# A change to a kernel

A Trainium2 kernel in Tile. Each change is traced through the code before it is run; then its result is given, and at the end why.

## The inputs

From the reference program:

~~~python
D_MODEL = 1024
BATCH = 1
SEQ = 1024
DEPTH = 1
DEC_BATCH = 1
DEC_SEQ = 1024
PAST_LEN = 128
N_META = 16
GRID_W = 64
HEAD_DIM = 64
N_Q_HEADS = 8
N_KV_HEADS = 2
ATTN_WIDTH = N_Q_HEADS * HEAD_DIM
KV_WIDTH = N_KV_HEADS * HEAD_DIM
LRU_WIDTH = D_MODEL - ATTN_WIDTH
LRU_BLOCKS = 8
LRU_BLOCK_W = LRU_WIDTH // LRU_BLOCKS
IN_WIDTH = ATTN_WIDTH + 2 * KV_WIDTH + 2 * LRU_WIDTH
CONV_W = 4
CONV_LEFT = 2
LRU_C = 8.0
ROPE_AXIS_DIM = HEAD_DIM // 2
ROPE_THETA = 10000.0
Q_BLOCK = 128
FFN_HIDDEN = -(-8 * D_MODEL // (3 * 256)) * 256
EPS = 1e-6
kernel_name = "hymba_griffin_axial_gqa_encoder"
_drawn_inputs = setup_inputs
def setup_inputs(seed: int = 0) -> dict:
    key = jax.random.key(seed)
    ks = jax.random.split(key, 24)
    f32 = jnp.float32
    nrm = lambda k, shape, scale: scale * jax.random.normal(k, shape, f32)
    gain = lambda k, shape: 1.0 + 0.02 * jax.random.normal(k, shape, f32)
    u = jax.random.uniform(ks[14], (DEPTH, 2, LRU_WIDTH), f32, minval=0.9, maxval=0.999)
    s = u ** (1.0 / LRU_C)
    lru_lam = jnp.log(s) - jnp.log1p(-s)
    return {
        "x_prompt": jax.random.normal(ks[0], (BATCH, SEQ, D_MODEL), f32),
        "x_sample": jax.random.normal(ks[1], (DEC_BATCH, DEC_SEQ, D_MODEL), f32),
        "meta_tokens": nrm(ks[2], (N_META, D_MODEL), 1.0),
        "norm_mix_g": gain(ks[3], (DEPTH, D_MODEL)),
        "w_in": nrm(ks[4], (DEPTH, D_MODEL, IN_WIDTH), D_MODEL ** -0.5),
        "q_norm_g": gain(ks[5], (DEPTH, HEAD_DIM)),
        "k_norm_g": gain(ks[6], (DEPTH, HEAD_DIM)),
        "conv_w": nrm(ks[7], (DEPTH, CONV_W, LRU_WIDTH), CONV_W ** -0.5),
        "conv_b": nrm(ks[8], (DEPTH, LRU_WIDTH), 0.01),
        "lru_w_a": nrm(ks[9], (DEPTH, 2, LRU_BLOCKS, LRU_BLOCK_W, LRU_BLOCK_W), LRU_BLOCK_W ** -0.5),
        "lru_b_a": nrm(ks[10], (DEPTH, 2, LRU_WIDTH), 0.01),
        "lru_w_x": nrm(ks[11], (DEPTH, 2, LRU_BLOCKS, LRU_BLOCK_W, LRU_BLOCK_W), LRU_BLOCK_W ** -0.5),
        "lru_b_x": nrm(ks[12], (DEPTH, 2, LRU_WIDTH), 0.01),
        "lru_lam": lru_lam,
        "attn_out_g": gain(ks[15], (DEPTH, ATTN_WIDTH)),
        "lru_out_g": gain(ks[16], (DEPTH, LRU_WIDTH)),
        "w_out": nrm(ks[17], (DEPTH, D_MODEL, D_MODEL), D_MODEL ** -0.5),
        "norm_ffn_g": gain(ks[18], (DEPTH, D_MODEL)),
        "w_gate_up": nrm(ks[19], (DEPTH, D_MODEL, 2 * FFN_HIDDEN), D_MODEL ** -0.5),
        "w_down": nrm(ks[20], (DEPTH, FFN_HIDDEN, D_MODEL), FFN_HIDDEN ** -0.5),
        "final_norm_g": gain(ks[21], (D_MODEL,)),
    }
def setup_inputs(seed=0):
    import zlib
    import numpy as np
    out = dict(_drawn_inputs(seed))
    spreads = {}
    factors = {'q_norm_g': 4.66,
     'k_norm_g': 4.675,
     'lru_b_a': 21.95,
     'lru_b_x': 8.0,
     'attn_out_g': 14.993,
     'lru_out_g': 15.025,
     'norm_ffn_g': 5.18,
     'final_norm_g': 7.489}
    for name, (base, spread) in spreads.items():
        noise = np.random.default_rng([zlib.crc32(name.encode()), seed]).standard_normal(out[name].shape)
        drawn = base * np.exp(spread * noise) if base else spread * noise
        out[name] = __import__('jax').numpy.asarray(drawn.astype(out[name].dtype))
    for name, factor in factors.items():
        out[name] = (out[name] * factor).astype(out[name].dtype)
    return out
~~~

## The kernel

This version passes the check below. Parts that the changes do not touch are left out, as marked.

~~~python
from contextlib import ExitStack
import concourse.bass as bass
import concourse.tile as tile
from concourse import mybir
from concourse._compat import with_exitstack
from concourse.masks import make_identity
F32 = mybir.dt.float32
F32R = mybir.dt.float32r
AF = mybir.ActivationFunctionType
ALU = mybir.AluOpType
AX = mybir.AxisListType
PSUM = bass.MemoryType.PSUM
P = 128
D = 1024
KD = D // P
NT = 1024
TT = NT // P
# ... lines 18 to 20 left out
NH = 8
NKV = 2
LW = 512
CT = LW // P
# ... lines 25 to 39 left out
class Engine:
# ... lines 41 to 59 left out
    def __getattr__(self, op):
        fn = getattr(self.eng, op)
        def emit(*args, **kw):
# ... lines 63 to 68 left out
            ins = [a for a in aps if not any(a is o for o in aps[:1])]
# ... lines 70 to 101 left out
class Plan:
# ... lines 103 to 107 left out
        self.tiles = {}
        self.slots = {}
        self.last = {}
        self.bufs = {"rope_sm": 1, "_sm_": 4, "_ps_g_": 5, "_ps_d_": 3}
    @staticmethod
    def key(ap):
        dims = list(ap.ap)
        lo = ap.offset % dims[0][0] if dims[0][0] else ap.offset
        hi = lo + 1
# ... lines 117 to 155 left out
    def done(self, ins, outs, end):
# ... lines 157 to 174 left out
    def spawn(self, g, wait=0.0):
        self.tasks.append([self.now + wait, g])
        return g
# ... lines 178 to 195 left out
    def wait_for(self, cond):
        while not cond():
            self.idle()
# ... lines 199 to 204 left out
def hymba_kernel(ctx, tc, ins, outs, dbg=None):
# ... lines 206 to 210 left out
    spawn, tick, live, wait_for, finish, drain = (
        plan.spawn, plan.tick, plan.live, plan.wait_for, plan.finish, plan.drain)
    sb = ctx.enter_context(tc.tile_pool(name="sb", bufs=1))
    ctx.enter_context(tc.manual_schedule())
    def slot(tag, shape, dt=F32, name=None):
        return sb.tile(shape, dt, tag=tag, name=name or tag)
    def fv(ap):
        return ap.bitcast(F32)
    def dump(name, ap):
        if dbg is not None and name in dbg:
# ... lines 221 to 228 left out
    sm = ctx.enter_context(tc.tile_pool(name="sm", bufs=4))
# ... lines 230 to 240 left out
    g_att = sb.tile([P, CT], F32, name="g_att")
# ... lines 242 to 244 left out
    def bcast_rows(ap, n=P):
        return ap[None, :].to_broadcast([n, ap.shape[0]])
# ... lines 247 to 291 left out
        ab, e, t, t2, acc, mx = (w(i) for i in range(6))
# ... lines 293 to 315 left out
    class WStream:
# ... lines 317 to 333 left out
        def split(self, hi=None, lo=None):
# ... lines 335 to 339 left out
            hi = slot(f"wh{i % 2}", [P, 4, 256], F32R, name="whi") if hi is None else hi
            lo = slot(f"wl{i % 2}", [P, 4, 256], F32R, name="wlo") if lo is None else lo
# ... lines 342 to 364 left out
    def chain(*gs):
        for g in gs:
            yield from g
    S_Q = [f"s{i}" for i in range(4)]
    S_Z = [f"s{i}" for i in range(4, 8)]
    S_K, S_C, S_CH, S_CL, S_XIN, S_GW, S_GR = (f"s{i}" for i in range(10, 17))
    w_in = ins["w_in"][0]
    w_out = ins["w_out"][0]
    def norm_task(src, dst, g_b, n):
        ss = sm.tile([P, 1], F32, tag="ss", name="ss")
        act.activation(dst[:n], src[:n], AF.Square, accum_out=ss[:n])
        yield
        r = rstd(ss[:n], n, D)
        yield
        dve.scalar_tensor_tensor(dst[:n], src[:n], r[:n], g_b[:n], ALU.mult, ALU.mult)
    def trans_half(mk, xn, xs, c0, n, hf):
# ... lines 381 to 384 left out
        hi, lo = xs[hf][:, :, c0:c0 + n], xs[2 + hf][:, :, c0:c0 + n]
# ... lines 386 to 390 left out
        T.x = ins["x"][b]
        kv = [[(slice(0, 256), wcols(w_in, kh, 512, 256))] for kh in range(2)]
        items = []
        for ct in range(CT):
# ... lines 395 to 403 left out
        T.ws = WStream(items, lambda i: pool if i >= (4 if b else 2) else dve, True)
        T.xa, T.xb = (("XH0", "XL0"), ("XH1", "XL1"))[::1 if b == 0 else -1]
        T.xs = [None] * 4
        T.g = sm.tile([P, D], F32, tag="rope", name="gmix", bufs=1)
        T.xt = {}
        T.xn = {}
# ... lines 410 to 414 left out
        T.xt[t] = slot(XT_TAGS[t % 4], [P, D], name="xt")
        sync.dma_start(out=T.xt[t], in_=T.x[t * P:(t + 1) * P, :])
    def xnorm(T, t):
        T.xn[t] = slot(XN_TAGS[t % 4], [P, D], name="xn")
# ... lines 419 to 421 left out
    def xload_all(T, ts):
        for t in ts:
# ... lines 424 to 427 left out
            else:
                T.xn[t] = slot((S_CH, S_CL, "s2", "s3", None, None, S_XIN, S_GW)[t], [P, D], name="xn")
            sync.dma_start(out=T.xn[t], in_=T.x[t * P:(t + 1) * P, :])
    def xnorm_all(T, ts, mk):
        for t in ts:
            ss = sm.tile([P, 2], F32, tag="ssf", name="ssx")
            for hf in range(2):
                act.activation(mk([P, 512], "jk"), T.xn[t][:, hf * 512:hf * 512 + 512], AF.Square,
                               accum_out=ss[:, hf:hf + 1])
            yield
            pool.tensor_tensor(ss[:, 0:1], ss[:, 0:1], ss[:, 1:2], ALU.add)
            r = rstd(ss[:, 0:1], P, D)
# ... lines 440 to 442 left out
            T.xdone.add(t)
    def xtrans_all(T, hf, ts, mk, gap):
        for t in ts:
            while t not in T.xdone:
# ... lines 447 to 449 left out
    def p1(T, b):
        T.st = ExitStack()
        ps = T.ps = T.st.enter_context(tc.tile_pool(name="ps", bufs=1, space=PSUM))
        st = ExitStack()
        ps_a = st.enter_context(tc.tile_pool(name="ps_a", bufs=1, space=PSUM))
        T.tset, T.ti = (0, 1, 2), 0
# ... lines 456 to 466 left out
        T.bank, T.bank_t = bank, bank_t
# ... lines 468 to 470 left out
        ktok = slot(S_K, [P, TT, P], name="ktok")
        vst = slot("V", [P, TT, NKV, P], F32R, name="vst")
        qtok = []
        def norm_rope(ps, dst, C, S, nt, H, tmp, prev, done):
            n = nt * H * HD
            while live(*prev):
                yield
            xnn, sq = tmp(n)
            act.activation(sq.rearrange("p (t d) -> p t d", t=nt), ps, AF.Square)
            yield
            ss = sm.tile([P, nt * H], F32, tag=f"ssh{nt * H}", name="ssh")
            dve.tensor_reduce(ss.rearrange("p (t h) -> p t h", t=nt), sq.rearrange("p (t h d) -> p t h d", t=nt, d=HD),
                              AX.X, ALU.add)
# ... lines 484 to 491 left out
            done.append(1)
            while b == 0 and not T.rope_k:
# ... lines 494 to 510 left out
            dve.tensor_tensor(dst, dst, sq.rearrange("p (t d) -> p t d", t=nt), ALU.add)
            done.append(2)
# ... lines 513 to 522 left out
        def q_rope(qc, t, tmp):
            dst = qtok[t // 2][:, :, qc * 256:qc * 256 + 256]
            yield from norm_rope(dst, dst, ropeC["q"][:, t:t + 2, :], ropeS["q"][:, t:t + 2, :], 2, 4,
                                 tmp, [], r_done[(qc, t)])
        def q_ropes():
            while (0, 0) not in r_done or b == 0 and live(rp):
                yield
            yield from q_rope(0, 0, rope_tmp(lambda: slot(S_GR, [P, D], name="ropet")))
            while live(*lru_tasks):
                yield
            for qc, t in ((1, 0), (0, 2), (1, 2), (0, 4), (1, 4), (0, 6), (1, 6)):
                while (qc, t) not in r_done:
                    yield
                yield from q_rope(qc, t, rope_tmp(lambda: sm.tile([P, D], F32, tag="rope", name="ropet", bufs=1)))
                yield ROPE_GAP
        def kv_post(ps, t, nt, tmp, prev):
# ... lines 539 to 541 left out
            dve.tensor_tensor(vst[:, t:t + nt, :, HD:P], vs, fv(vst[:, t:t + nt, :, 0:HD]), ALU.subtract)
            yield from norm_rope(ps[:, :, 0:128], ktok[:, t:t + nt, :], ropeC["k"][:, t:t + nt, :],
                                 ropeS["k"][:, t:t + nt, :], nt, NKV, tmp, prev,
                                 r_done.setdefault(t, []))
        def kv_meta_post(kp):
# ... lines 547 to 549 left out
            dve.tensor_tensor(vmeta[:, :, HD:P], vs, fv(vmeta[:, :, 0:HD]), ALU.subtract)
            tmp = slot(S_Q[3], [P, 512], name="ropem")[:NM, 0:256]
            act.copy(tmp[:, 128:256], kp[:, 0:128])
            act.activation(tmp[:, 0:128], tmp[:, 128:256], AF.Square)
            yield
            ss = sm.tile([P, NKV], F32, tag="ssh2", name="ssh")
            dve.tensor_reduce(ss[:NM], tmp[:, 0:128].rearrange("p (h d) -> p h d", d=HD), AX.X, ALU.add)
# ... lines 557 to 571 left out
        def q_mm(qc, wbase, order, ready):
            banks = []
            for kh in range(2):
                wh, wl = ws.take(wbase + kh)
                for t in range(TT):
                    i = t // 2
                    if kh == 0 and t % 2 == 0:
                        ready(order[i])
                        banks.append(bank(order[i], [P, 2, 256], "qp"))
                    tok_half(banks[i][:, t % 2, :], NM + t * P, P, wh, wl, kh,
                             kh == 0 and t % 2 == 0, kh == 1 and t % 2 == 1)
                    if t % 2 == 1 and kh == 1:
                        if not qtok:
                            wait_for(lambda: CT - 1 in live_g)
                            qtok.extend(slot(S_Q[i], [P, 2, 512], name=f"qtok{i}") for i in range(4))
                        spawn(q_post(banks[i], t - 1, qc))
# ... lines 588 to 595 left out
        def xin_of(ct):
            if ct == len(xins) and ct < 2:
                xin = slot(("s0", S_XIN)[ct], [P, L + 4], name="xin")
                pool.memset(xin[:, 0:2], 0.0)
                pool.memset(xin[:, L + 2:L + 3], 0.0)
                xins.append(xin)
                css.append(slot(("s1", S_C)[ct], [P, L], name="c"))
            return xins[ct % 2]
        def lru_buffers():
# ... lines 605 to 608 left out
            gwr = B_["gwr"] = slot(S_GR, [P, 4, P], name="gwr")
# ... lines 610 to 612 left out
            B_["gwt"] = slot(S_GW, [P, 2, 4, P], F32R, name="gwt")
            gw_load(0)
        def gw_load(ct):
            for e in range(2):
                for i, nm in enumerate(("lru_w_a", "lru_w_x")):
                    sync.dma_start(
                        out=B_["gwr"][e * 64:(e + 1) * 64, 2 * i:2 * i + 2, e * 64:(e + 1) * 64],
                        in_=ins[nm][0, :, 2 * ct + e].rearrange("d i j -> i d j"))
        def gate_task(ct, d, c0, c1):
# ... lines 622 to 626 left out
            else:
                tr = ltr[cnt[0] % (5 if ct < CT - 1 else 3)]
                cnt[0] += 1
            a, v, w_ = la[:, o:o + n], lv[:, o:o + n], lw[:, o:o + n]
            for i, (dst, hb) in enumerate(((tr, hb_a), (v, hb_x))):
                while next_t() > 0.1:
# ... lines 633 to 640 left out
            dve.scalar_tensor_tensor(v, v, 1.0, css[ct % 2][:, c0:c1], ALU.add, ALU.mult)
# ... lines 642 to 644 left out
            dve.scalar_tensor_tensor(w_, w_, 1.0, tr, ALU.add, ALU.mult)
        def conv_task(ct):
            xin, cs = xins[ct % 2], css[ct % 2]
            dve.tensor_scalar(cs, xin[:, 0:L], convw[:, ct, 0:1], convb[:, ct:ct + 1], ALU.mult, ALU.add)
            dve.scalar_tensor_tensor(cs, xin[:, 1:1 + L], convw[:, ct, 1:2], cs, ALU.mult, ALU.add)
            yield
            dve.scalar_tensor_tensor(cs, xin[:, 2:2 + L], convw[:, ct, 2:3], cs, ALU.mult, ALU.add)
            dve.scalar_tensor_tensor(cs, xin[:, 3:3 + L], convw[:, ct, 3:4], cs, ALU.mult, ALU.add)
# ... lines 653 to 655 left out
        def lru_task(ct):
            while b == 0 and live(lr):
                yield
            live_c[ct] = spawn(conv_task(ct))
            while live(live_c[ct]) or T.n_g < ct:
                yield
            if ct == 0:
                while T.n_mm < 1 or b == 1 and live(T.after):
# ... lines 664 to 670 left out
            dve.tensor_tensor(gwt[:, 1], gwr, fv(gwt[:, 0]), ALU.subtract)
            if ct + 1 < CT:
                gw_load(ct + 1)
            dve.tensor_copy(ch, cs)
            dve.tensor_tensor(cl, cs, fv(ch), ALU.subtract)
            yield
            live_g[ct] = []
            for i, (d, c0, c1) in enumerate([(0, 0, NM), (0, NM, NM + 512), (0, NM + 512, L),
                                             (1, NM + 512, L), (1, NM, NM + 512)]):
                if ct and i == 0:
                    while ct - 1 not in live_f or live(live_f[ct - 1]):
                        yield
                if ct and i == 3:
                    while ct - 1 not in live_r or live(live_r[ct - 1]):
                        yield
                while ct == CT - 1 and i > 3 and live(live_g[ct][i - 3]):
                    yield
                live_g[ct].append(spawn(gate_task(ct, d, c0, c1)))
                if i:
                    yield
            while live(*live_g[ct]):
# ... lines 692 to 697 left out
            while ct == 0 and (T.n_kv == 0 or live(*r0_tasks)):
                yield
            rec = sm.tile([P, NT], F32, tag="rope", name="rec", bufs=1)
            mul = pool if ct < CT - 1 else dve
            def fwd():
                mul.tensor_tensor(lv[:, sf], lv[:, sf], lw[:, sf], ALU.mult)
                yield
                dve.tensor_tensor_scan(lv[:, 0:NM], la[:, 0:NM], lv[:, 0:NM], 0.0, ALU.mult, ALU.add)
                yield
                dve.tensor_tensor_scan(rec, la[:, NM:L], lv[:, NM:L], lv[:, NM - 1:NM], ALU.mult, ALU.add)
            def rev():
                yield
                mul.tensor_tensor(lv[:, sr], lv[:, sr], lw[:, sr], ALU.mult)
                yield
                dve.tensor_tensor_scan(lv[:, sr][:, ::-1], la[:, sr][:, ::-1], lv[:, sr][:, ::-1], 0.0,
                                       ALU.mult, ALU.add)
                yield
                (pool if ct < CT - 1 else dve).tensor_tensor(rec, rec, lv[:, sr], ALU.add)
            live_f[ct] = spawn(fwd())
            live_r[ct] = spawn(rev())
            yield
            while live(live_f[ct], live_r[ct], *live_z[ct]):
# ... lines 720 to 722 left out
        def gelu_task(ct, o, r0):
            t = z[ct][:, r0:r0 + 512]
            act.activation(t, o, AF.Square, scale=GELU_A ** 0.5)
            yield
            dve.scalar_tensor_tensor(t, t, 1.0, o, ALU.add, ALU.mult)
# ... lines 728 to 730 left out
            dve.scalar_tensor_tensor(t, t, 1.0, o, ALU.add, ALU.mult)
# ... lines 732 to 734 left out
        T.n_g = T.n_mm = T.n_kv = 0
        class LruMM:
# ... lines 737 to 757 left out
            def evac(self, ai):
# ... lines 759 to 763 left out
                if lin:
# ... lines 765 to 771 left out
                    if c1 == L:
                        lru_tasks.append(spawn(lru_task(ct)))
                else:
# ... lines 775 to 777 left out
                    live_z.setdefault(ct, []).append(spawn(gelu_task(ct, o, c0 - NM)))
# ... lines 779 to 793 left out
        def xm_task():
            xm = slot(S_C, [P, D], name="xm")
            sync.dma_start(out=xm[:NM], in_=ins["meta_tokens"])
            yield 6.0
            yield from norm_task(xm, xmn, T.g, NM)
# ... lines 799 to 801 left out
        def split_task(bufs):
            for hi, lo in bufs:
                ws.split(hi, lo)
                ws.load()
                yield
        def kv_mm(t, tag, w, tmp):
# ... lines 808 to 812 left out
            r_tasks.append(spawn(kv_post(kp, t, 1, lambda n: (tmp[:, 0], tmp[:, 1]), [])))
        if b == 0:
# ... lines 815 to 817 left out
            xmn = slot(S_GR, [P, D], name="xmn")
            second = (wx[:, 0], wx[:, 1]), (wx[:, 2], wx[:, 3])
            xm = spawn(xm_task(), 9.0)
            early = spawn(split_task(second), 12.0)
            setup = slot(S_Z[3], [P, 1024], name="setup")
            rp, lr = spawn(setup_rope(T, setup)), spawn(setup_lru(setup), 20.0)
            nx = T.nx
            for t in range(TT + 1):
                if t + 2 < TT:
                    nx.append(spawn(xnorm(T, t + 2)))
                if t < TT:
# ... lines 829 to 834 left out
                for hf in range(2):
                    if t < TT:
# ... lines 837 to 840 left out
                if t == 4:
                    finish(early, xm)
# ... lines 843 to 852 left out
            r_tasks.append(spawn(kv_meta_post(mp)))
        else:
            second = [tuple(slot(tag, [P, 4, 256], F32R, name="wkv") for tag in tags)
                      for tags in (("s6", "s7"), ("s3", "s5"))]
            early = spawn(split_task(second))
            mm0 = LruMM(0, first)
        mm0.rest(() if b == 0 else range(NPIN))
        if b == 1:
            finish(early)
            ktmp = sm.tile([P, 4, 2, P], F32, tag="rope", name="kropet", bufs=1)
            for t in range(TT):
# ... lines 864 to 868 left out
        T.n_kv = TT
        for ct in range(1, CT):
            LruMM(ct, (ws.take(2 + 2 * ct, False), ws.take(3 + 2 * ct, False))).rest()
        def z_task():
            while live(T.k_task):
                yield
            zw = T.zw = [slot(t, [P, CT, NT], F32R, name="zw") for t in T.xa]
            zs = T.zs = slot("wl0", [P, NT], name="zs")
            zq = slot("wh0", [P, NT], name="zq")
            for ct in range(CT):
                while live(lru_tasks[ct]):
                    yield
                act.mul(zw[0][:, ct], z[ct], g_lru[:, ct:ct + 1])
                act.activation(zs if ct == 0 else zq, z[ct], AF.Square)
                yield
                dve.scalar_tensor_tensor(zw[1][:, ct], z[ct], g_lru[:, ct:ct + 1], fv(zw[0][:, ct]),
                                         ALU.mult, ALU.subtract)
                if ct:
                    dve.tensor_tensor(zs, zs, zq, ALU.add)
                T.n_z = ct + 1
                yield
        def h_task():
            while live(T.k_task, *lru_tasks):
                yield
            T.h = slot("H", [P, TT, D], name="h")
            for t in range(TT):
                sync.dma_start(out=T.h[:, t, :], in_=T.x[t * P:(t + 1) * P, :])
        def k_prep():
            while T.n_g < CT:
                yield
            T.kh = kh_ = [slot(t, [P, L], F32R, name="kh") for t in (S_C, S_CH)]
            T.kl = kl_ = [slot(t, [P, L], F32R, name="kl") for t in (S_CL, S_GW)]
            tps = []
            for c0 in (0, 512, 1024):
                tp = bank(f"a{c0 // 512}", [P, 512], "ktp")
                tps.append(tp)
# ... lines 905 to 911 left out
            for i, tp in enumerate(tps):
                cc = slice(i * 512, min(i * 512 + 512, L))
                n = cc.stop - cc.start
                for v in range(NKV):
                    same = slice(v * HD, (v + 1) * HD)
                    act.copy(kh_[v][same, cc], tp[same, :n])
                    parts.append((v, same, slice((1 - v) * HD, (2 - v) * HD), cc, tp[same, :n]))
            for v, same, other, cc, src in parts:
                dve.tensor_tensor(kl_[v][same, cc], src, fv(kh_[v][same, cc]), ALU.subtract)
                sync.dma_start(out=fv(kh_[v][other, cc]), in_=fv(kh_[v][same, cc]))
                sync.dma_start(out=fv(kl_[v][other, cc]), in_=fv(kl_[v][same, cc]))
        T.n_z = 0
        T.ropes = spawn(q_ropes())
        def ready(o):
            if o[0] == "t":
                wait_for(lambda: T.n_g == CT)
            if o[0] == "d":
                finish(*live_z[CT - 1][int(o[1]):int(o[1]) + 1])
        for _ in q_mm(0, 10, ("a0", "a1", "d0", "a2"), ready):
            pass
        T.q1 = q_mm(1, 12, ("d1", "t0", "t1", "d0"), ready)
        for kh, t in T.q1:
            if t == 0:
                T.k_task = spawn(k_prep())
                spawn(h_task())
            if t == TT - 1:
                break
        T.z_task = spawn(z_task())
        finish(T.k_task)
        st.close()
        T.r_done = r_done
        T.vst, T.qtok = vst, qtok
    def attention(T, b):
        vst, qtok, kh_, kl_ = T.vst, T.qtok, T.kh, T.kl
        bank, bank_t = T.bank, T.bank_t
        T.tset = (0, 1)
        S = T.st.enter_context(tc.tile_pool(name="ps_s", bufs=1, space=PSUM)).tile([P, 3, 512], F32, name="S")
        dve.memset(S[:, 2, 346:348], NEG)
        n_op = [0]
        def out_block(aw, wt, t, c0, n, r):
            n_op[0] += 1
            op = bank("d0" if T.n_pv == 4 * NH and n_op[0] % 2 else "d1", [P, 512], "op")[:, :n]
            cs_ = slice(c0, c0 + n)
            for ct in range(CT):
                a_h, a_l = aw(ct)
                w_h, w_l = wt(ct)
                mm3(op, a_h, a_l, w_h, w_l, ct == 0, ct == CT - 1)
                if ct < CT - 1 and (n == 512 or ct == 1):
                    yield
            dve.scalar_tensor_tensor(T.h[:, t, cs_], op, r(), T.h[:, t, cs_], ALU.mult, ALU.add)
            yield True
        wl_t = {}
        def wl_raw(ck):
            raw = slot(f"wr{ck % 2}", [P, CT, 256], name="wlraw")
# ... lines 966 to 973 stand in the diff
                pool.tensor_tensor(lo[:, ct], raw[:, ct], fv(hi[:, ct]), ALU.subtract)
            wl_t[ck] = (hi, lo)
        def out_l():
            raws = [wl_raw(0), wl_raw(1)]
            while live(T.z_task):
                yield
            sp = bank("t2", [P, TT, 2], "sp")
            for t in range(TT):
                pe.matmul(sp[:, t, :], lhsT=T.zs[:, t * P:(t + 1) * P], rhs=ones2, start=True, stop=True)
            ssl = sm.tile([P, TT], F32, tag="ssl", name="ssl")
            dve.tensor_copy(ssl, sp[:, :, 0])
            rl = rstd(ssl, P, LW, TT)
            def splits(cks):
                for ck in cks:
                    yield from wl_split(ck, raws.pop(0))
                    if ck < 2:
                        raws.append(wl_raw(ck + 2))
            spawn(splits((0, 1)))
            for ck in range(4):
                while ck not in wl_t:
                    yield
                yield
                hi, lo = wl_t[ck]
                for t in range(TT):
                    yield from out_block(
                        lambda ct: (T.zw[0][:, ct, t * P:(t + 1) * P], T.zw[1][:, ct, t * P:(t + 1) * P]),
                        lambda ct: (hi[:, ct, :], lo[:, ct, :]), t, ck * 256, 256, lambda: rl[:, t:t + 1])
                    T.n_l += 1
                if ck < 2:
                    spawn(splits((ck + 2,)))
                if ck == 2:
                    T.wa_task = spawn(wa_task())
        pt_b = []
# ... lines 1007 to 1013 stand in the diff
            sync.dma_start(out=raw, in_=w_out[pr * 256:pr * 256 + 256, hf * 512:hf * 512 + 512].rearrange(
                "(k p) c -> p k c", p=P))
            return raw
        def wa_task():
            raws = [wa_raw(0), wa_raw(1)]
            for i in range(4):
                hf, pr = divmod(i, 2)
                while T.n_l < (3 * TT + 4, 4 * TT)[hf]:
                    yield
                cs = slice(hf * 512, hf * 512 + 512)
                act.copy(T.zw[0][:, 2 * pr:2 * pr + 2, cs], raws[i])
                yield
                for k, eng in enumerate((dve, pool)):
                    eng.tensor_tensor(T.zw[1][:, 2 * pr + k, cs], raws[i][:, k], fv(T.zw[0][:, 2 * pr + k, cs]), ALU.subtract)
                if i < 2:
                    raws.append(wa_raw(i + 2))
                yield
                T.n_wa = i + 1
        NSUB = 4 * NH * 2
        later = []
        def qs_prep(qb, pr):
            wait_for(lambda: len(T.r_done.get((pr // 2, qb * 2), "")) > 2)
            tp = bank("t2", [P, 256], "qtp")
            for s in range(2):
                pe.transpose(tp[:, s * P:(s + 1) * P], qtok[qb][:, s, pr * P:(pr + 1) * P], idf)
# ... lines 1039 to 1041 left out
            later.append(lambda: dve.tensor_tensor(e[64:128], tp[0:64], fv(e[0:64]), ALU.subtract))
            later.append(lambda: dve.tensor_tensor(o[0:64], tp[64:128], fv(o[64:128]), ALU.subtract))
# ... lines 1044 to 1046 left out
        def scores(j):
            hh, s = (j // 2) % NH, j % 2
# ... lines 1049 to 1053 left out
        def rowmax(j):
            m3 = sm.tile([P, 4], F32, tag="m3", name="m3")
# ... lines 1056 to 1059 left out
        def expo(j):
# ... lines 1061 to 1063 left out
            ssum = sm.tile([P, 1], F32, tag="ssum", name="ssum")
            act.activation(pt.rearrange("p (a b) -> p a b", a=3), S[:, :, :347], AF.Exp, bias=nm, accum_out=ssum)
            p_t[j] = (pt, ssum)
        def normalise(j):
            pt, ssum = p_t[j]
            r = sm.tile([P, 1], F32, tag="rsum", name="rsum")
            dve.reciprocal(r, ssum)
            pool.tensor_tensor(pt[:, :L], pt[:, :L], r.to_broadcast([P, L]), ALU.mult)
        def p_trans(j, part):
# ... lines 1073 to 1080 left out
            hi, lo = pt_b[u][:, 0, ks, cols], pt_b[u][:, 1, ks, cols]
            act.copy(hi, tp)
            later.append(lambda: dve.tensor_tensor(lo, tp, fv(hi), ALU.subtract))
        def p_trans_meta(hd):
# ... lines 1085 to 1089 left out
            later.append(lambda: dve.tensor_tensor(pt_m[:, u, 1, :], tp, fv(pt_m[:, u, 0, :]), ALU.subtract))
        at_t = {}
        def pv(hd):
            qb, hh = hd // NH, hd % NH
            u = hd % 2
            v = hh // 4
            if hh == 0:
                at_t[qb] = slot(("wh0", "s0", "s1", "s2")[qb], [P, CT, 256], name="attnT")
            o = bank("d0", [P, 256], "pvo")
            for k in range(TT):
                for s in range(2):
                    pe.matmul(o, lhsT=vst[:, k, v, :], rhs=pt_b[u][:, s, k, :], start=(k == 0 and s == 0), stop=False)
                if k == 3:
                    yield
            for s in range(2):
                pe.matmul(o, lhsT=vmeta[:, v, :], rhs=pt_m[:, u, s, :], start=False, stop=(s == 1))
            keep = slice((hh % 2) * HD, (hh % 2 + 1) * HD)
            other = slice((1 - hh % 2) * HD, (2 - hh % 2) * HD)
            dst = at_t[qb][keep, hh // 2, :]
            act.copy(dst, o[other])
            dve.tensor_tensor(dst, o[keep], dst, ALU.add)
# ... lines 1111 to 1135 stand in the diff
            def ra(s):
                if not rs:
                    sp = bank("t2", [P, 2, 2], "spa")
                    for i in range(2):
                        pe.matmul(sp[:, i, :], lhsT=at_t[qb][:, 0, i * P:(i + 1) * P], rhs=ones2, start=True, stop=True)
                    ssa = sm.tile([P, 2], F32, tag="ssa", name="ssa")
                    dve.tensor_copy(ssa, sp[:, :, 0])
                    rs.append(rstd(ssa, P, LW, 2))
                return rs[0][:, s:s + 1]
            for hf in range(2):
                while T.n_wa < 2 * hf + 2:
                    yield False
                for s in range(2):
                    yield from out_block(
                        lambda ct: (ah[:, ct, s * P:(s + 1) * P], al[:, ct, s * P:(s + 1) * P]),
                        lambda ct: tuple(w[:, ct, hf * 512:hf * 512 + 512] for w in T.zw),
                        qb * 2 + s, hf * 512, 512, lambda: ra(s))
            T.a_done = qb + 1
        def fill():
            yield from out_l()
            for qb in range(4):
# ... lines 1157 to 1187 stand in the diff
        def flush():
            for f in later:
                f()
            later.clear()
        flush()
        for j in range(-1, NSUB + 2):
            if 0 <= j < NSUB:
                normalise(j)
            if j + 1 < NSUB:
                scores(j + 1)
                rowmax(j + 1)
            flush()
            tick(TK)
            if j == 1:
                assert next(T.q1, None) is None
                pt_b.extend(slot(t, [P, 2, TT, 256], F32R, name="pt") for t in T.xb)
            if 0 <= j - 1 < NSUB:
                p_trans(j - 1, 0)
                flush()
            if j + 1 < NSUB:
# ... lines 1208 to 1213 left out
                for _ in range(4):
                    next(T.q1)
            elif not next(filler, None):
                next(filler, None)
            if 0 <= j - 1 < NSUB:
                p_trans(j - 1, 1)
                if j % 2 == 0:
                    p_trans_meta((j - 1) // 2)
            if (j + 3) % 4 == 0 and 4 <= j + 3 < NSUB:
                qs_prep((j + 3) // 16, ((j + 3) // 4) % 4)
            T.n_sub = j + 2
            tick(TK)
# ... lines 1226 to 1241 stand in the diff
    def ffn(T, b, nxt):
        h = T.h
        out = outs[b]
        st = ExitStack()
        ps_g = st.enter_context(tc.tile_pool(name="ps_g", bufs=5, space=PSUM))
        ps_d = st.enter_context(tc.tile_pool(name="ps_d", bufs=3, space=PSUM))
        ws = T.ws2
        x2a = [slot(t, [P, 4, NT], F32R, name="x2" + t) for t in T.xa]
# ... lines 1250 to 1260 stand in the diff
            raw = slot((S_CH, S_CL)[t % 2], [P, D], name="wdraw")
            sync.dma_start(out=raw, in_=ins["w_down"][0, t * P:(t + 1) * P, :])
            if t % 3 == 1:
                both = slot("V", [P, 2, D], F32R, name="wdv")
                hi, lo = both[:, 0], both[:, 1]
            else:
                a_, b_ = ("s6", "s7") if t % 3 == 0 else (S_K, S_C)
                hi = slot(a_, [P, D], F32R, name="wdh")
                lo = slot(b_, [P, D], F32R, name="wdl")
            act.copy(hi, raw)
            pool.tensor_tensor(lo, raw, fv(hi), ALU.subtract)
            wd_t[t] = (hi, lo)
        def gu(t, side=None, begin=lambda kh: None):
            accs = [ps_g.tile([P, 512], F32, tag="g", name="gu") for _ in range(4)]
            ah = slot(f"s{2 * (t % 3)}", [P, NT], F32R, name="acth")
            al = slot(f"s{2 * (t % 3) + 1}", [P, NT], F32R, name="actl")
            for kh in range(2):
                wh, wl = ws.take(2 * t + kh)
                begin(kh)
                for i in range(4):
                    w0 = (i % 2) * P
                    c0 = (i // 2) * 512
                    while side and not done[kh] >= set(range(c0 // P, c0 // P + 4)):
                        next(side)
                    for k in range(4):
# ... lines 1286 to 1288 left out
                        if side and k % 2:
                            next(side, None)
                    if kh == 1 and i % 2 == 1:
                        g, u = accs[i - 1], accs[i]
                        sg = slot(S_XIN if i == 1 else S_GW, [P, 2, 512], name="silu")
                        act.activation(sg[:, 0], g, AF.Tanh, scale=0.5)
                        dve.scalar_tensor_tensor(sg[:, 1], sg[:, 0], 1.0, g, ALU.add, ALU.mult)
                        dve.scalar_tensor_tensor(sg[:, 0], sg[:, 1], 0.5, u, ALU.mult, ALU.mult)
                        act.copy(ah[:, c0:c0 + 512], sg[:, 0])
                        dve.tensor_tensor(al[:, c0:c0 + 512], sg[:, 0], fv(ah[:, c0:c0 + 512]), ALU.subtract)
            act_t[t] = (ah, al)
        def down(ts, tmps=None):
            for t in range(TT):
                for hf in range(2):
                    op = ps_d.tile([P, 512], F32, tag="d", name="dn")
                    cs_ = slice(hf * 512, hf * 512 + 512)
                    for i, ht in enumerate(ts):
                        ah, al = act_t[ht]
                        wh, wl = wd_t[ht]
                        mm3(op, ah[:, t * P:(t + 1) * P], al[:, t * P:(t + 1) * P], wh[:, cs_], wl[:, cs_],
                            i == 0, i == len(ts) - 1)
                    if tmps is None or hf == 0:
                        dve.tensor_tensor(h[:, t, cs_], op, h[:, t, cs_], ALU.add)
                    else:
                        tmp = tmps[:, t % 2]
                        act.copy(tmp, op)
                        pool.tensor_tensor(h[:, t, cs_], tmp, h[:, t, cs_], ALU.add)
                    yield t, hf
        def final(t, junk):
            ss = sm.tile([P, 2], F32, tag="ssf", name="ssf")
            for hf in range(2):
                jk = mk_g([P, 512], "jk") if junk is None else junk[:, hf * 512:hf * 512 + 512]
                act.activation(jk, h[:, t, hf * 512:hf * 512 + 512], AF.Square, accum_out=ss[:, hf:hf + 1])
            yield
            pool.tensor_tensor(ss[:, 0:1], ss[:, 0:1], ss[:, 1:2], ALU.add)
            r = rstd(ss[:, 0:1], P, D)
            yield
# ... lines 1326 to 1332 stand in the diff
        wd_load(0)
        wd_load(1)
        gu(1)
        gf_b = slot(S_GR, [P, D], name="gfin")
        sync.dma_start(out=gf_b, in_=bcast_rows(ins["final_norm_g"]))
        if nxt is None:
            groups = [[t, t + 1] for t in range(0, NHT - 4, 2)] + [[NHT - 4], [NHT - 3, NHT - 2, NHT - 1]]
        else:
            groups = [[t, t + 1] for t in range(0, NHT, 2)]
        mk_d = lambda sh, nm: ps_d.tile(sh, F32, tag="d", name=nm)
        mk_g = lambda sh, nm: ps_g.tile(sh, F32, tag="g", name=nm)
        nxt_gu = 2
        def begin(kh):
            if kh == 0:
# ... lines 1347 to 1350 left out
                nxt.xdone = set()
                nxt.nx = [spawn(xnorm_all(nxt, ts, mk_d), w) for ts, w in (((0, 3, 5), 3.5), ((2, 4, 1), 5.0))]
            else:
                nxt.ws.split()
                xs_alloc(nxt, 0)
                nxt.tr = spawn(xtrans_all(nxt, 0, (0, 2, 3, 4, 5, 1), mk_d, 0.8))
        for i, g in enumerate(groups):
            while nxt_gu <= min(NHT - 1, g[-1] + 1):
                wd_load(nxt_gu)
                if nxt is not None and nxt_gu == NHT - 1:
                    p1_begin(nxt, b + 1)
                    sync.dma_start(out=nxt.g, in_=bcast_rows(ins["norm_mix_g"][0]))
# ... lines 1363 to 1370 left out
        if nxt is not None:
# ... lines 1372 to 1376 left out
            def rest():
                spawn(xnorm_all(nxt, (6, 7), mk_g), 3.0)
                while live(nxt.tr):
                    yield
                yield from xtrans_all(nxt, 1, (0, 2, 3, 4, 5, 1), mk_g, 0.8)
                for hf in range(2):
                    yield from xtrans_all(nxt, hf, (6, 7), mk_g, 0.8)
            rest_t = spawn(rest())
# ... lines 1385 to 1387 left out
            junk = slot("s2", [P, D], name="junk")
            def finals():
                for t in range(TT):
                    yield from final(t, junk)
            nxt.after = spawn(finals(), 1.0)
        else:
            for t, hf in down(groups[-1]):
                tick()
                if hf == 1:
                    spawn(final(t, None))
            drain()
        st.close()
    def ffn_stream(T):
        wgu = ins["w_gate_up"][0]
        items = []
        for t in range(NHT):
            for kh in range(2):
                items.append([
# ... lines 1406 to 1408 left out
        T.ws2 = WStream(items, lambda i: pool if i % 2 else dve)
# ... lines 1410 to 1413 left out
    for T in trunks:
        T.ffn_begin = lambda T=T: ffn_stream(T)
    T = trunks[0]
    p1_begin(T, 0)
    xload(T, 0)
    sync.dma_start(out=T.g, in_=bcast_rows(ins["norm_mix_g"][0]))
# ... lines 1420 to 1424 left out
    T.nx = []
    for t in range(2):
        T.nx.append(spawn(xnorm(T, t)))
# ... lines 1428 to 1434 left out
_INS = ['meta_tokens', 'norm_mix_g', 'w_in', 'q_norm_g', 'k_norm_g', 'conv_w', 'conv_b',
        'lru_w_a', 'lru_b_a', 'lru_w_x', 'lru_b_x', 'lru_lam', 'attn_out_g', 'lru_out_g', 'w_out',
        'norm_ffn_g', 'w_gate_up', 'w_down', 'final_norm_g']
# ... lines 1438 to 1446 left out
def build(inputs, dbg_shapes=None):
# ... lines 1448 to 1450 left out
    arrays, ins = {}, {}
# ... lines 1452 to 1456 left out
    ins["x"] = [a[0] for a in xs]
    for n in _INS:
        ins[n] = put("in_" + n, inputs[n])
    ins["rope"] = put("in_rope", rope_tables())
    outs = [nc.dram_tensor(f"out_{i}", (1, NT, D), F32, kind="ExternalOutput").ap()[0] for i in range(2)]
    dbg = {n: nc.dram_tensor(n, s, F32, kind="ExternalOutput").ap() for n, s in (dbg_shapes or {}).items()}
    with tile.TileContext(nc) as tc:
        hymba_kernel(tc, ins, outs, dbg)
    return nc, arrays
def kernel(**inputs):
    from concourse.bass_utils import run_bass_kernel_spmd
    nc, arrays = build(inputs)
    r = run_bass_kernel_spmd(nc, [arrays], core_ids=[0])
    return tuple(r.results[0][f"out_{i}"] for i in range(2))
~~~

## The check

Each version is built for the chip and then run in the instruction-level simulator with its race detector on. The run must end, and the outputs must be finite and agree with the reference within bounds. A version can fail by a data race, a semaphore race, a deadlock, NaN or inf, wrong values, a read of memory that it has not written, or a refusal by the build. The simulator fills memory that was never written with NaN and refuses most reads of bytes that still belong to an earlier tile. Tile gives a tile its slot at its first write; tiles of one tag take their slots in the order in which the code first writes them, while other ready work may be reordered; a deadlock over slots is found when the kernel is built.

## Change 1, to the kernel above

~~~diff
--- before.py
+++ after.py
@@ -966,8 +966,8 @@
             sync.dma_start(out=raw, in_=w_out[LW:, ck * 256:(ck + 1) * 256].rearrange("(k p) c -> p k c", p=P))
             return raw
         def wl_split(ck, raw):
-            hi = slot(("wh1", "s7")[ck % 2], [P, CT, 256], F32R, name="wLh")
-            lo = slot(("wl1", "wl0")[ck % 2], [P, CT, 256], F32R, name="wLl")
+            hi = slot(("s7", "wh1")[ck % 2], [P, CT, 256], F32R, name="wLh")
+            lo = slot(("wl0", "wl1")[ck % 2], [P, CT, 256], F32R, name="wLl")
             act.copy(hi, raw)
             for ct in range(CT):
                 yield
@@ -1007,7 +1007,7 @@
         p_tags = [S_GR, "s4", "s5", "s6"]
         pt_m = slot(S_K, [NM, 2, 2, 256], F32R, name="ptm")
         qs_t = slot(S_XIN, [P, 2, 2, 256], F32R, name="qs")
-        T.n_l = T.n_wa = T.n_prep = T.n_pv = T.a_done = T.n_x2 = T.n_sub = 0
+        T.n_l = T.n_wa = T.n_prep = T.n_pv = T.a_done = T.n_sub = 0
         def wa_raw(i):
             hf, pr = divmod(i, 2)
             raw = slot(f"wr{pr}", [P, 2, 512], name="woraw")
@@ -1111,25 +1111,24 @@
             T.n_pv = hd + 1
             yield
         a_t = {}
-        def a_prep():
-            for qb in range(4):
-                for ct in range(CT):
-                    while T.n_pv < qb * NH + 2 * ct + 2 or T.a_done < qb or T.n_l < 3 * TT:
-                        yield
-                    at = at_t[qb]
-                    if ct == 0:
-                        a_t[qb] = tuple(slot(t, [P, CT, 256], F32R, name=t + "a") for t in ("wh1", "wl1"))
-                    ah, al = a_t[qb]
-                    act.mul(ah[:, ct], at[:, ct], g_att[:, ct:ct + 1])
+        def a_prep(qb):
+            while T.n_l < (3 + qb % 2) * TT or T.a_done < qb - 1 or T.n_pv < qb * NH + 2:
+                yield
+            at = at_t[qb]
+            ah, al = a_t[qb] = tuple(slot(t, [P, CT, 256], F32R, name=t + "a")
+                                     for t in (("s7", "wl0"), ("wh1", "wl1"))[qb % 2])
+            for ct in range(CT):
+                while T.n_pv < qb * NH + 2 * ct + 2:
                     yield
-                    dve.scalar_tensor_tensor(al[:, ct], at[:, ct], g_att[:, ct:ct + 1], fv(ah[:, ct]), ALU.mult, ALU.subtract)
-                    yield
-                    act.activation(at[:, ct], at[:, ct], AF.Square)
-                    yield
-                    if ct:
-                        pool.tensor_tensor(at[:, 0], at[:, 0], at[:, ct], ALU.add)
-                        yield
-                    T.n_prep += 1
+                act.mul(ah[:, ct], at[:, ct], g_att[:, ct:ct + 1])
+                yield
+                dve.scalar_tensor_tensor(al[:, ct], at[:, ct], g_att[:, ct:ct + 1], fv(ah[:, ct]), ALU.mult, ALU.subtract)
+                yield
+                act.activation(at[:, ct], at[:, ct], AF.Square)
+                yield
+                if ct:
+                    pool.tensor_tensor(at[:, 0], at[:, 0], at[:, ct], ALU.add)
+                T.n_prep += 1
         def out_a(qb):
             ah, al = a_t[qb]
             rs = []
@@ -1157,31 +1156,36 @@
                 while T.n_prep < (qb + 1) * CT:
                     yield False
                 yield from out_a(qb)
-        x2 = T.x2 = []
-        X2S = ["s7", "s0", "s3", "s1", S_C, S_GR, S_XIN, S_GW]
-        X2_FREE = [lambda: T.a_done > 0, lambda: T.a_done > 1, lambda: T.a_done > 1 and T.n_sub > 60,
-                   lambda: T.a_done > 2] + [lambda: T.a_done > 2 and T.n_sub >= NSUB] * 2 + \
-                  [lambda: T.a_done > 3] * 2
-        def x2norm():
+        x2 = T.x2 = {}
+        X2S = ["s0", "s3", S_C, "s1", S_GR, S_XIN, S_GW, "s4"]
+        X2_SUB = [0, 60, NSUB, 0, NSUB + 3, NSUB, NSUB, NSUB + 3]
+        X2_OUT = [2, 2, 2, 3, 3, 3, 4, 4]
+        T.x2_done = set()
+        def x2norm(t, g2):
+            while T.a_done < X2_OUT[t] or T.n_sub < X2_SUB[t] or not g2:
+                yield
+            x2[t] = slot(X2S[t], [P, D], name="x2n")
+            yield from norm_task(T.h[:, t, :], x2[t], g2[0], P)
+            yield
+            T.x2_done.add(t)
+        def x2norms():
+            g2 = []
+            for t in range(TT):
+                spawn(x2norm(t, g2))
             while T.a_done < 1 or live(T.ropes):
                 yield
-            g2 = sm.tile([P, D], F32, tag="rope", name="gffn", bufs=1)
-            sync.dma_start(out=g2, in_=bcast_rows(ins["norm_ffn_g"][0]))
+            g = sm.tile([P, D], F32, tag="rope", name="gffn", bufs=1)
+            sync.dma_start(out=g, in_=bcast_rows(ins["norm_ffn_g"][0]))
             yield 4.0
-            for t in range(TT):
-                while not X2_FREE[t]():
-                    yield
-                x2.append(slot(X2S[t], [P, D], name="x2n"))
-                yield from norm_task(T.h[:, t, :], x2[t], g2, P)
-                T.n_x2 = t + 1
-                yield
+            g2.append(g)
         def ffn_start():
             while T.a_done < 3:
                 yield
             T.ffn_begin()
         ffn_t = spawn(ffn_start())
-        spawn(x2norm())
-        spawn(a_prep())
+        spawn(x2norms())
+        for qb in range(4):
+            spawn(a_prep(qb))
         filler = fill()
         pvs = iter(())
         qs_prep(0, 0)
@@ -1226,16 +1230,14 @@
         for _ in pvs:
             pass
         xs = T.x2s = [slot(t, [P, 4, NT], F32R, name="x2" + t) for t in T.xb]
-        early = []
+        T.x2_in = [set(), set()]
         for step in filler:
             if step is False:
                 plan.idle()
             tick()
-            while len(early) < T.n_x2:
-                t = len(early)
+            for t in sorted(T.x2_done - T.x2_in[0]):
                 trans_half(bank_t, x2[t], [xs[0], None, xs[1]], t * P, P, 0)
-                early.append(t)
-        T.n_early = len(early)
+                T.x2_in[0].add(t)
         finish(ffn_t)
         dump(f"h1{b}", T.h)
         T.st.close()
@@ -1250,11 +1252,13 @@
         xs = [T.x2s[0], x2a[0], T.x2s[1], x2a[1]]
         def x2t(hf, ts):
             for t in ts:
-                wait_for(lambda: T.n_x2 > t)
+                if t in done[hf]:
+                    continue
+                wait_for(lambda: t in T.x2_done)
                 trans_half(lambda sh, nm: ps_d.tile(sh, F32, tag="d", name=nm), T.x2[t], xs, t * P, P, hf)
                 done[hf].add(t)
                 yield
-        done = [set(range(T.n_early)), set()]
+        done = T.x2_in
         act_t = {}
         wd_t = {}
         def wd_load(t):
@@ -1326,7 +1330,7 @@
             dve.scalar_tensor_tensor(h[:, t, :], h[:, t, :], r, gf_b, ALU.mult, ALU.mult)
             sync.dma_start(out=out[t * P:(t + 1) * P, :], in_=h[:, t, :])
             yield
-        side = chain(x2t(0, range(T.n_early, 4)), x2t(1, range(4)), x2t(0, range(max(4, T.n_early), 8)), x2t(1, range(4, 8)))
+        side = chain(x2t(0, range(4)), x2t(1, range(4)), x2t(0, range(4, 8)), x2t(1, range(4, 8)))
         gu(0, side)
         for _ in side:
             pass
~~~

### Trace

1. The hunks, in order.
- `wl_split`: tags for `hi`/`lo` swap parity: ck 0, 2 use "s7"/"wl0"; ck 1, 3 use "wh1"/"wl1".
- Counter `T.n_x2` is dropped.
- `a_prep` becomes one task per qb; `ah`/`al` take ("s7","wl0") for even qb, ("wh1","wl1") for odd; new gates; the yield after the Pool add goes.
- `x2` becomes a dict; new tags `X2S`, gates `X2_SUB`, `X2_OUT`; one task per t; `x2norms` loads `g` (tag "rope", bufs=1).
- The spawns follow.
- Attention tail: transposes run from `T.x2_done`, recorded in `T.x2_in[0]`.
- `x2t` skips tiles in `done[hf]`; `done = T.x2_in`.
- `side` uses fixed ranges.

2. The `sb` pool has `bufs=1`, so each tag is one slot. A new tile's first write waits until every access of the previous tile of that tag is done. A later instruction on the previous tile that depends on the new tile closes a cycle.

3. Who holds "wl0" when `wl_split(0, ...)` starts? `z_task` has `zs = T.zs = slot("wl0", [P, NT], name="zs")`. Its last readers are the eight matmuls in `out_l`, `lhsT=T.zs[:, t * P:(t + 1) * P]`. These follow `while live(T.z_task)` and precede `spawn(splits((0, 1)))`. They read only `zs` and `ones2`, so `lo` for ck 0 waits on them and nothing waits back.

4. Who holds "s7" then? `S_Z` is s4..s7, and `setup` uses `S_Z[3]`. The allocation of `z` is left out. The printed reads of `z[ct]` are in `z_task`, which has ended before the splits start. For b = 1, `second` ("s6","s7") is consumed in `p1`. Before the change ck 1 took "s7" about five yields later in the same `splits` task, with no gate in between, so the move crosses no gate. "wh1"/"wl1" are now taken later than before, which is further from the `T.q1` weights.

5. Reuse inside `out_l`: ck 2 is split after ck 0's eight blocks (`T.n_l` = 8), ck 3 after ck 1's (`T.n_l` = 16). Parity still pairs 0 with 2 and 1 with 3. The ck 2 weights are last read when `T.n_l` reaches 24, the ck 3 weights at 32.

6. `a_prep` gate `T.n_l < (3 + qb % 2) * TT`:
- qb 0: "s7"/"wl0", needs 24, the end of ck 2. Matches.
- qb 1: "wh1"/"wl1", needs 32, the end of ck 3. Matches.
- qb 2: "s7"/"wl0" last held by `a_t[0]`; needs `T.a_done >= 1`, set after `out_a(0)` has emitted all blocks.
- qb 3: "wh1"/"wl1" last held by `a_t[1]`; needs `T.a_done >= 2`.
`at_t[qb]` exists once `T.n_pv >= qb*8 + 2`, since `pv` creates it at `hh == 0`.

7. `T.n_prep` is now shared by four tasks. Can `fill` pass `T.n_prep < (qb + 1) * CT` with counts from qb+1 while qb is unfinished? Task qb+1 no longer waits for `out_a(qb)`. Suppose `T.n_l` rises late and `T.n_pv` is far ahead.
- qb 0 and 1: task 0 opens at `T.n_l` = 24, task 1 at 32. Between lie eight blocks of two filler steps each (a yield at ct 1, then `yield True`). Task 0 has 12 yields, 3 per ct. `fill` reaches the test only after `out_l` ends, when `T.n_l` = 32. If task 0 is held by `T.n_pv < 8`, task 1 is held by `T.n_pv < 10`, so it cannot count first.
- qb 1 and 2: task 2 needs `a_done >= 1`. `out_a(0)` takes 16 filler steps after 32, plus the wait on `T.n_wa >= 4`; task 1 starts at 32.
- qb 2 and 3: task 2 opens at `a_done` = 1, task 3 at 2, with 16 steps of `out_a(1)` between; `T.n_pv` orders ct 3 of task 2 (24) before task 3 (26).
How far `tick` advances a task is left out. The printed gates give each earlier task a head start of at least 16 filler steps for 12 yields, so no miscount is shown.

8. The dropped yield: Pool adds `at[:, ct]` into `at[:, 0]`, then `T.n_prep += 1`. The add is emitted before the count, so the matmul in `ra` on `at_t[qb][:, 0]` follows it as a tracked read after write. The next ACT instruction reads `at[:, ct+1]`, other bytes.

9. `x2norm` reads `T.h[:, t, :]`. `out_a(qb)` finishes rows 2qb and 2qb+1, so t needs `a_done >= t//2 + 1` = 1,1,2,2,3,3,4,4. `X2_OUT` = 2,2,2,3,3,3,4,4 meets each.

10. Previous holder of each `X2S` tag. `NSUB` = 64; trip j ends with `T.n_sub = j + 2`; the last trip j = 65 gives 67 = `NSUB + 3`, so that gate is reachable.
- t 0, "s0": `at_t[1]`, last read in `out_a(1)`; gate `a_done >= 2`.
- t 1, "s3": `qtok[3]`, last `qs_prep` at j + 3 = 60, j = 57, ending with `n_sub` = 59; gate 60.
- t 2, `S_C`: `kh_[0]`; `scores(63)` is emitted at j = 62, `n_sub` = 64; gate 64.
- t 3, "s1": `at_t[2]`; gate `a_done >= 3`.
- t 4, `S_GR`, and t 7, "s4": both in `p_tags`; the last `p_trans(63, 1)` and `p_trans_meta(31)` are at j = 64; gate 67.
- t 5, `S_XIN`: `qs_t`, read by `scores`; gate 64.
- t 6, `S_GW`: `kl_[1]`; gate 64, and `a_done >= 4`.
All eight tags differ, so no x2 tile waits on another.

11. Later holders in `ffn`. `gu(0)` allocates `ah`/`al` on "s0"/"s1", first written after i = 1, kh = 1, which needs `done[1]` ⊇ {0..3}. x2[0] and x2[3] are then transposed in both halves, and both lie in 0..3. `sg` on `S_XIN` (x2[5]) is written at the same point. Is x2[5] read out by then? `side` gains steps at `k % 2`: 8 in kh 0, 4 more in kh 1 before that point, 12 in all, besides forced ones. The chain has at most 16 yields, with x2[5] half 1 at most 14th. At kh 0, i = 0 forces half 0 of 0..3, and i = 2 forces half 0 of 4..7. Four remain, and i = 2, 3 give four steps. All are emitted within kh 0. That also covers `S_GW` (x2[6]). "s4" returns in `gu(2)`, `S_GR` as `gf_b`, `S_C` in a `wd_load` with t % 3 = 2, all after `for _ in side`.

12. Can `next(side)` raise at exhaustion? It runs only while a tile of `done[kh]` is missing, and every (hf, t) is in the chain or already in the set. `continue` skips only tiles whose half 0 was written into `T.x2s` in attention.

13. Up to eight `norm_task`s may overlap on tag "ss" of `sm` (bufs=4). How many hold a slot at once? Tiles 6 and 7 open at `a_done` = 4, and 3, 4, 5 at 3. Five at once needs `a_done` = 3 before `n_sub` = 60, and then t 0 and t 3 run early (gate 0), t 1 opens at 60, t 2 and 5 at 64, t 4 at 67. Tiles 0, 1, 2 may open together at `a_done` = 2: three, within four slots. `rstd` is left out.

14. `g` is loaded under the old gate; `not g2` holds every reader until the DMA is emitted. Engines and operands are unchanged; no tag grows, [P, D] fp32 being 4 KiB.

15. No step reaches a failure. The riskiest new access is `ah`/`al` on reused slots, closed by `while T.n_l < (3 + qb % 2) * TT or T.a_done < qb - 1`. The open risks are the shared `T.n_prep` count and small-tile slots under overlapping norms, both resting on left-out timing. The forecast is a pass.

Verdict before the run: it passes the check (chance of passing: 70 in 100).

### Result

The version passed the check.

## Why change 1 passed

A near version deadlocked:

~~~text
DeadlockException: Deadlock detected!
Tile wraw_16790 (needed by I-16791, InstDMACopy from kernel.py::77) is waiting for a slot of tag 'wr0' of pool 'sb' (bufs=1); all of that tag's slots are held by wraw_16619.
Tile x2n_16213 (needed by I-16215, InstActivation from kernel.py::100) is waiting for a slot of tag 's1' of pool 'sb' (bufs=1); all of that tag's slots are held by attnT_14903.
Tile spa_16289 (needed by I-16290, InstMatmult from kernel.py::100) is waiting for a slot of tag 't2' of pool 'ps' (bufs=1); all of that tag's slots are held by qtp_16228.
If the tiles on a line above must be live at the same time, raise bufs= for their tag or give some of them another tag.
[cut]
~~~

From that version to this one:

~~~diff
--- before.py
+++ after.py
@@ -1158,9 +1158,10 @@
                 yield from out_a(qb)
         x2 = T.x2 = {}
-        X2S = ["s0", "s3", "s1", S_C, S_GR, S_XIN, S_GW, "s4"]
-        X2_SUB = [0, 60, 0, NSUB, NSUB + 3, NSUB, NSUB, NSUB + 3]
+        X2S = ["s0", "s3", S_C, "s1", S_GR, S_XIN, S_GW, "s4"]
+        X2_SUB = [0, 60, NSUB, 0, NSUB + 3, NSUB, NSUB, NSUB + 3]
+        X2_OUT = [2, 2, 2, 3, 3, 3, 4, 4]
         T.x2_done = set()
         def x2norm(t, g2):
-            while T.a_done < max(2, t // 2 + 1) or T.n_sub < X2_SUB[t] or not g2:
+            while T.a_done < X2_OUT[t] or T.n_sub < X2_SUB[t] or not g2:
                 yield
             x2[t] = slot(X2S[t], [P, D], name="x2n")
~~~

The rule comes from the code and the message: `sb` has `bufs=1`, so a tile's first write waits until the previous tile of its tag is released. The weakest place is the `x2n` tile on "s1". That tag holds `at_t[2]`, by `("wh0", "s0", "s1", "s2")[qb]`, and the `spa` matmul of `out_a(2)` reads it last. That matmul is certainly emitted once `T.a_done` = 3.

This version gives "s1" to t = 3 with `X2_OUT[3]` = 3. The near version gave it to t = 2 under `max(2, t // 2 + 1)` = 2 with `X2_SUB` 0. That gate covers the rows of `T.h` but not the slot.

The message fits: `x2n_16213` (I-16215, an activation) waits for 's1', held by `attnT_14903`. `spa_16289`, likely the one of `out_a(2)`, waits for 't2', held by `qtp_16228`. The kernel opens `tc.manual_schedule()`, so ScalarE's instructions keep the order in which the kernel wrote them. Likely `qtp` is read by ScalarE work queued behind I-16215 (those lines of `qs_prep` are left out), which closes the cycle. `wraw_16790` likely only waits behind it.

Swapping the tags alone, with gate 2 at t = 3, is not run. The simulator pass settles nothing about the chip.

The trace in hindsight. The forecast was right. Step 10 decided it: 't 3, "s1": `at_t[2]`; gate `a_done >= 3`'. Step 15 ranked `ah`/`al` as the riskiest access; the near version broke on `x2n`.

Step 4 miscounts: "about five yields later". `wl_split` yields once per ct, so four times. It also says that the printed reads of `z[ct]` are in `z_task`, but `gelu_task` reads `z[ct]` too, in place, and `lru_task` waits for it before `z_task` takes that `ct`. Its conclusion stands.

Step 13 is wrong that five norms at once need `a_done` = 3 before `n_sub` = 60. The gates require only `a_done` >= 3, and a later arrival at 3 brings t 3 closer to t 2 and t 5 (gate 64) and t 4 (gate 67).

Step 4 rested on the left-out allocation of `z`, step 10 partly on the left-out bodies of `scores` and `p_trans`, steps 7 and 13 on left-out `tick` and `rstd`. The pass settles both open doubts for this build: the shared `T.n_prep` count gave no wrong values, and the overlapping norms gave no deadlock on "ss".

To carry over. When a tile moves onto a tag of a `bufs=1` pool, find the last reader of the previous tile on that tag and check that the emission gate passes that reader. A gate that only says the new tile's input is ready does not free the slot.
